# Splitting eight layer-1 weight chunks (22 to 29) ahead of time during attention, staged in the `ot` tile and kept in DRAM

A Trainium2 kernel in Tile, reviewed for correctness before it was run.

## The reference

~~~python
import jax, jax.numpy as jnp
from jax import lax
import numpy as np
D_MODEL = 1024
BATCH = 1
SEQ = 512
DEPTH = 2
HEAD_DIM = 64
N_HEADS_FOX = 8
N_HEADS_MOBA = 8
MIX_WIDTH = (N_HEADS_FOX + N_HEADS_MOBA) * HEAD_DIM
FOX_QKV_W = 3 * N_HEADS_FOX * HEAD_DIM
MOBA_QKV_W = 3 * N_HEADS_MOBA * HEAD_DIM
EVEN_IN_W = FOX_QKV_W + N_HEADS_FOX + MOBA_QKV_W + MIX_WIDTH
Q_BLOCK = 128
MOBA_BLOCK = 256
MOBA_TOPK = 3
ROPE_THETA = 500000.0
ROT_DIM = HEAD_DIM // 4
CONV_WIDTH = 31
CONV_CH = D_MODEL
NORM_EPS = 1e-6
LN_EPS = 1e-5
kernel_name = "fox_moba_conformer_hybrid"
def rms_norm(x, g):
    xf = x.astype(jnp.float32)
    y = xf * lax.rsqrt(jnp.mean(xf * xf, axis=-1, keepdims=True) + NORM_EPS)
    return (y * g.astype(jnp.float32)).astype(x.dtype)
def layer_norm(x, g, b):
    xf = x.astype(jnp.float32)
    mu = jnp.mean(xf, axis=-1, keepdims=True)
    xc = xf - mu
    y = xc * lax.rsqrt(jnp.mean(xc * xc, axis=-1, keepdims=True) + LN_EPS)
    return (y * g.astype(jnp.float32) + b.astype(jnp.float32)).astype(x.dtype)
def partial_rope(x, pos):
    half = ROT_DIM // 2
    inv_freq = ROPE_THETA ** (-jnp.arange(half, dtype=jnp.float32) / half)
    ang = pos.astype(jnp.float32)[:, None] * inv_freq[None, :]
    cos = jnp.cos(ang)[None, :, None, :]
    sin = jnp.sin(ang)[None, :, None, :]
    xf = x[..., :ROT_DIM].astype(jnp.float32)
    x1, x2 = xf[..., :half], xf[..., half:]
    rot = jnp.concatenate([x1 * cos - x2 * sin, x2 * cos + x1 * sin], axis=-1).astype(x.dtype)
    return jnp.concatenate([rot, x[..., ROT_DIM:]], axis=-1)
def fox_attention(q, k, v, logf):
    B, H, S, D = q.shape
    nqb = S // Q_BLOCK
    scale = D ** -0.5
    c = jnp.cumsum(logf, axis=-1)
    q_blocks = q.reshape(B, H, nqb, Q_BLOCK, D).transpose(2, 0, 1, 3, 4)
    c_blocks = c.reshape(B, H, nqb, Q_BLOCK).transpose(2, 0, 1, 3)
    k_pos = jnp.arange(S)
    def one_block(args):
        qb, cb, blk = args
        q_pos = blk * Q_BLOCK + jnp.arange(Q_BLOCK)
        logits = jnp.einsum('bhqd,bhkd->bhqk', qb, k).astype(jnp.float32) * scale
        logits = logits + cb[..., None] - c[:, :, None, :]
        logits = jnp.where(k_pos[None, :] <= q_pos[:, None], logits, -jnp.inf)
        p = jax.nn.softmax(logits, axis=-1)
        return jnp.einsum('bhqk,bhkd->bhqd', p.astype(v.dtype), v)
    out = lax.map(one_block, (q_blocks, c_blocks, jnp.arange(nqb)))
    return out.transpose(1, 0, 3, 2, 4).reshape(B, S, H, D)
def moba_attention(q, k, v):
    B, H, S, D = q.shape
    nqb = S // Q_BLOCK
    nblk = -(-S // MOBA_BLOCK)
    s_pad = nblk * MOBA_BLOCK
    scale = D ** -0.5
    pad = ((0, 0), (0, 0), (0, s_pad - S), (0, 0))
    kb = jnp.pad(k, pad).reshape(B, H, nblk, MOBA_BLOCK, D)
    vb = jnp.pad(v, pad).reshape(B, H, nblk, MOBA_BLOCK, D)
    kmean = jnp.mean(kb.astype(jnp.float32), axis=3)
    ksel = min(MOBA_TOPK, nblk)
    h_idx = jnp.arange(H)[:, None, None]
    blk_ids = jnp.arange(nblk)
    in_blk = jnp.arange(MOBA_BLOCK)
    def one_chunk(n):
        b = n // nqb
        q0 = (n % nqb) * Q_BLOCK
        own = q0 // MOBA_BLOCK
        qc = lax.dynamic_slice(q, (b, 0, q0, 0), (1, H, Q_BLOCK, D))[0]
        kb_b = lax.dynamic_index_in_dim(kb, b, 0, keepdims=False)
        vb_b = lax.dynamic_index_in_dim(vb, b, 0, keepdims=False)
        km_b = lax.dynamic_index_in_dim(kmean, b, 0, keepdims=False)
        gate = jnp.einsum('hqd,hnd->hqn', qc.astype(jnp.float32), km_b)
        gate = jnp.where(blk_ids[None, None, :] < own, gate, -jnp.inf)
        _, idx = lax.top_k(gate, ksel)
        valid = idx < own
        kg = kb_b[h_idx, idx]
        vg = vb_b[h_idx, idx]
        lp = jnp.einsum('hqd,hqnld->hqnl', qc, kg).astype(jnp.float32) * scale
        lp = jnp.where(valid[..., None], lp, -jnp.inf).reshape(H, Q_BLOCK, ksel * MOBA_BLOCK)
        k_own = lax.dynamic_index_in_dim(kb_b, own, 1, keepdims=False)
        v_own = lax.dynamic_index_in_dim(vb_b, own, 1, keepdims=False)
        lo = jnp.einsum('hqd,hld->hql', qc, k_own).astype(jnp.float32) * scale
        q_pos = q0 + jnp.arange(Q_BLOCK)
        key_pos = own * MOBA_BLOCK + in_blk
        lo = jnp.where(key_pos[None, :] <= q_pos[:, None], lo, -jnp.inf)
        p = jax.nn.softmax(jnp.concatenate([lp, lo], axis=-1), axis=-1)
        pp = p[..., :ksel * MOBA_BLOCK].reshape(H, Q_BLOCK, ksel, MOBA_BLOCK).astype(v.dtype)
        po = p[..., ksel * MOBA_BLOCK:].astype(v.dtype)
        return (jnp.einsum('hqnl,hqnld->hqd', pp, vg)
                + jnp.einsum('hql,hld->hqd', po, v_own))
    out = lax.map(one_chunk, jnp.arange(B * nqb))
    return out.reshape(B, nqb, H, Q_BLOCK, D).transpose(0, 1, 3, 2, 4).reshape(B, S, H, D)
def fox_moba_layer(x, norm_g, w_in, b_f, qn_fox, kn_fox, qn_moba, kn_moba, w_out):
    B, S, _ = x.shape
    h = rms_norm(x, norm_g)
    proj = h @ w_in
    fox_qkv, f_logit, moba_qkv, gate = jnp.split(
        proj, [FOX_QKV_W, FOX_QKV_W + N_HEADS_FOX, FOX_QKV_W + N_HEADS_FOX + MOBA_QKV_W], axis=-1)
    fox_qkv = fox_qkv.reshape(B, S, 3, N_HEADS_FOX, HEAD_DIM)
    qa = rms_norm(fox_qkv[:, :, 0], qn_fox)
    ka = rms_norm(fox_qkv[:, :, 1], kn_fox)
    va = fox_qkv[:, :, 2]
    logf = jax.nn.log_sigmoid((f_logit + b_f).astype(jnp.float32))
    out_a = fox_attention(qa.transpose(0, 2, 1, 3), ka.transpose(0, 2, 1, 3),
                          va.transpose(0, 2, 1, 3), logf.transpose(0, 2, 1))
    pos = jnp.arange(S)
    moba_qkv = moba_qkv.reshape(B, S, 3, N_HEADS_MOBA, HEAD_DIM)
    qb = partial_rope(rms_norm(moba_qkv[:, :, 0], qn_moba), pos)
    kb = partial_rope(rms_norm(moba_qkv[:, :, 1], kn_moba), pos)
    vb = moba_qkv[:, :, 2]
    out_b = moba_attention(qb.transpose(0, 2, 1, 3), kb.transpose(0, 2, 1, 3),
                           vb.transpose(0, 2, 1, 3))
    mix = jnp.concatenate([out_a, out_b], axis=2).reshape(B, S, MIX_WIDTH)
    return x + (mix * jax.nn.silu(gate)) @ w_out
def conformer_conv_layer(x, norm_g, w_in, conv_w, conv_b, ln_g, ln_b, w_out):
    h = rms_norm(x, norm_g)
    val, glu_gate, z = jnp.split(h @ w_in, 3, axis=-1)
    u = val * jax.nn.sigmoid(glu_gate)
    u = lax.conv_general_dilated(
        u, conv_w, window_strides=(1,), padding=((CONV_WIDTH - 1, 0),),
        dimension_numbers=('NWC', 'WIO', 'NWC'), feature_group_count=CONV_CH) + conv_b
    u = jax.nn.silu(layer_norm(u, ln_g, ln_b)) * jax.nn.silu(z)
    return x + u @ w_out
def setup_inputs(seed: int = 0) -> dict:
    key = jax.random.key(seed)
    ks = jax.random.split(key, 16)
    f32 = jnp.float32
    nrm = lambda k, shape, s: jax.random.normal(k, shape, f32) * s
    return {
        "x": jax.random.normal(ks[0], (BATCH, SEQ, D_MODEL), f32),
        "l0_norm": 1.0 + nrm(ks[1], (D_MODEL,), 0.02),
        "l0_w_in": nrm(ks[2], (D_MODEL, EVEN_IN_W), D_MODEL ** -0.5),
        "l0_b_f": jnp.linspace(2.0, 7.0, N_HEADS_FOX, dtype=f32) + nrm(ks[3], (N_HEADS_FOX,), 0.1),
        "l0_qn_fox": 1.0 + nrm(ks[4], (HEAD_DIM,), 0.02),
        "l0_kn_fox": 1.0 + nrm(ks[5], (HEAD_DIM,), 0.02),
        "l0_qn_moba": 1.0 + nrm(ks[6], (HEAD_DIM,), 0.02),
        "l0_kn_moba": 1.0 + nrm(ks[7], (HEAD_DIM,), 0.02),
        "l0_w_out": nrm(ks[8], (MIX_WIDTH, D_MODEL), MIX_WIDTH ** -0.5),
        "l1_norm": 1.0 + nrm(ks[9], (D_MODEL,), 0.02),
        "l1_w_in": nrm(ks[10], (D_MODEL, 3 * CONV_CH), D_MODEL ** -0.5),
        "l1_conv_w": nrm(ks[11], (CONV_WIDTH, 1, CONV_CH), CONV_WIDTH ** -0.5),
        "l1_conv_b": nrm(ks[12], (CONV_CH,), 0.02),
        "l1_ln_g": 1.0 + nrm(ks[13], (CONV_CH,), 0.02),
        "l1_ln_b": nrm(ks[14], (CONV_CH,), 0.02),
        "l1_w_out": nrm(ks[15], (CONV_CH, D_MODEL), CONV_CH ** -0.5),
    }
def reference(x, l0_norm, l0_w_in, l0_b_f, l0_qn_fox, l0_kn_fox, l0_qn_moba, l0_kn_moba, l0_w_out,
              l1_norm, l1_w_in, l1_conv_w, l1_conv_b, l1_ln_g, l1_ln_b, l1_w_out):
    even_params = [(l0_norm, l0_w_in, l0_b_f, l0_qn_fox, l0_kn_fox, l0_qn_moba, l0_kn_moba, l0_w_out)]
    odd_params = [(l1_norm, l1_w_in, l1_conv_w, l1_conv_b, l1_ln_g, l1_ln_b, l1_w_out)]
    for layer in range(DEPTH):
        if layer % 2 == 0:
            x = fox_moba_layer(x, *even_params[layer // 2])
        else:
            x = conformer_conv_layer(x, *odd_params[layer // 2])
    return x
_drawn_inputs = setup_inputs
def setup_inputs(seed=0):
    import zlib
    import numpy as np
    out = dict(_drawn_inputs(seed))
    spreads = {}
    factors = {'l0_norm': 8.0,
     'l0_qn_fox': 8.0,
     'l0_kn_fox': 8.0,
     'l0_qn_moba': 8.0,
     'l0_kn_moba': 8.0,
     'l1_norm': 23.429,
     'l1_conv_b': 24.31,
     'l1_ln_g': 47.5,
     'l1_ln_b': 49.117}
    for name, (base, spread) in spreads.items():
        noise = np.random.default_rng([zlib.crc32(name.encode()), seed]).standard_normal(out[name].shape)
        drawn = base * np.exp(spread * noise) if base else spread * noise
        out[name] = __import__('jax').numpy.asarray(drawn.astype(out[name].dtype))
    for name, factor in factors.items():
        out[name] = (out[name] * factor).astype(out[name].dtype)
    return out
~~~

## The kernel before

This version passed the check below.

Parts that the change does not touch are left out, as marked.

~~~python
from contextlib import ExitStack, nullcontext
from functools import partial
import concourse.bass as bass
import concourse.tile as tile
from concourse import mybir
from concourse._compat import with_exitstack
from concourse.masks import make_identity
F32 = mybir.dt.float32
F32R = mybir.dt.float32r
BF = mybir.dt.bfloat16
I32 = mybir.dt.int32
AF = mybir.ActivationFunctionType
ALU = mybir.AluOpType
AX = mybir.AxisListType
P = 128
S = 512
NT = S // P
D = 1024
KC = D // P
HD = 64
NH = 8
WIN0 = 4104
CONV = 31
NORM_EPS = 1e-6
LN_EPS = 1e-5
BIG = 1e30
WC = 256
WPAD = 260
POOLT = [10, 11, 12, 11, 10, 11]
POOLH = {(6, 0): 10, (7, 0): 10, (6, 1): 16, (7, 1): 15}
DMAS = (20, 21, 22, 23, 24, 25, 26, 27, 28, 29, 30, 31, 32, 33, 34, 35)
APARTS = 1
TMB = 6
NU = 3
MK = 4
PSPLIT = (0, 2, 3, 4, 5, 6, 8, 9, 10, 14, 16, 18)
V0 = 1
XO = 2
JO = (3, 5, 7, 7)
FL = 0
SEQ = ('20', 'c6', '21', 'c7', '30', 'n', '31')
LAG = 0
LAGA = 3
OUTW = (33, 34, 32, 35)
V6 = 3
Z6 = 8
ZK = 6
TW = (8, 16)
AQ = (4, 0, 7, 1, 0, 1, 2, 1, 3, 3, 2, 1, 6, 0)
DQ = (3, 5, 2, 0, 0, 2, 2, 2, 4, 3, 3, 5, 99)
C34 = 0
C35 = 3
def SPLIT_ENG(i, nc):
    if i in DMAS:
        return None
    return nc.gpsimd if i in PSPLIT else nc.vector
def XLO(t, nc):
    return nc.vector
CAST = (22, 26, 27, 28, 30, 31, 33, 34, 35)
PB = 4
PTB = 4
STK = 1
PTS = 3 * P
NLATE = 2
LATE1 = 0
LATE2 = 1
SIX = 2
L34 = (35,)
POS7 = 0
SP3 = 23
GLO = ()
KO = 4
KORD = (6, 0, 1, 2, 4, 5, 7, 3)
SPR = 1
WARM = 22
WARM2 = 2
HP = None
HP1 = None
WPARTS = 4
PACE = (0.6, 0.9, 0.9, 0.55)
@with_exitstack
def tile_kernel(ctx: ExitStack, tc: tile.TileContext, x, xt, w, small0, small1, l1_norm, out):
    nc = tc.nc
    V, A, G, T, SY = nc.vector, nc.scalar, nc.gpsimd, nc.tensor, nc.sync
    xr = x
    outr = out.rearrange("b s d -> (b s) d")
    consts = ctx.enter_context(tc.tile_pool(name="consts", bufs=1))
    main = ctx.enter_context(tc.tile_pool(name="main", bufs=1))
    small = ctx.enter_context(tc.tile_pool(name="small", bufs=4))
    dram = ctx.enter_context(tc.tile_pool(name="dram", bufs=1, space=bass.MemoryType.DRAM))
    ps = ctx.enter_context(tc.tile_pool(name="ps", bufs=1, space=bass.MemoryType.PSUM))
    def bank(tag, bufs):
        return ps.tile([P, 512], F32, tag=tag, name=tag, bufs=bufs)
    l1p = []
    turn = [0]
    def stbank():
        return bank("st", 1)
    def mmbank():
        turn[0] += 1
        return stbank() if l1p and turn[0] % 3 == 0 else bank("mm", 2)
    def tpbank():
        return bank("tp", 2)
# ... lines 103 to 106 left out
    def flat(pool, dt, tag, n, bufs, wide=WPAD):
        x = pool.tile([P, KC * wide], dt, tag=tag, name=tag, bufs=bufs)
        return x[:, :KC * n].rearrange("p (k n) -> p k n", k=KC)
    def w_ap(off, n, k, m):
        return bass.AP(tensor=w.tensor, offset=w.offset + off + k * n,
                       ap=[[KC * n, P], [1, m * n]])
    def load_w(off, n, parts):
        st = flat(main, F32, "wst", n, 2)
        m = KC // parts
        for k in range(0, KC, m):
            SY.dma_start(st[:, k:k + m, :].rearrange("p k n -> p (k n)"), w_ap(off, n, k, m))
        return st, n
    def split_w(w, ring, eng, parts, cast):
        (st, n), src = w
        if ring == "late":
            lo = l1p[0].tile([P, KC * WC], F32R, tag="gh", name="lo", bufs=1)
            lo = lo.rearrange("p (k n) -> p k n", k=KC)
            A.activation(lo, st, AF.Copy, scale=-1.0)
            G.dma_start(lo.bitcast(F32), st, accum_op=ALU.add)
            return None, lo
        if ring == "main":
            hi, lo = flat(main, F32R, "whi", n, 2), flat(main, F32R, "wlo", n, 2)
        else:
            hi, lo = (flat(l1p[0], F32R, "wx", n, 4, WC) for _ in range(2))
        m = KC // parts
        if cast:
            G.dma_start(hi.rearrange("p k n -> p (k n)"), w_ap(*src, 0, KC))
        for k in range(0, KC, m):
            ks = slice(k, k + m)
            if not cast:
                A.activation(hi[:, ks], st[:, ks], AF.Copy)
            if eng is None:
                A.activation(lo[:, ks], st[:, ks], AF.Copy, scale=-1.0)
            else:
                (V if eng is G and parts == 4 and k % 4 and V0 else eng).tensor_tensor(lo[:, ks], st[:, ks], hi[:, ks].bitcast(F32), op=ALU.subtract)
        if eng is None:
            G.dma_start(lo.bitcast(F32), st, accum_op=ALU.add)
        return hi, lo
    def big(name, dt=F32):
        return main.tile([P, KC, S], dt, tag="big", name=name, bufs=3)
    soon = tc.tile_pool(name="soon", bufs=1)
    so = soon.__enter__()
    attn = tc.tile_pool(name="attn", bufs=1)
    at = attn.__enter__()
    v0 = so.tile([P, 2 * KC * P], F32, name="v0")
    stk = [{(n, h): (at if b else so).tile([P, S], F32R, name=f"{n}{b}{h}")
            for n in ("q", "k", "kl") for h in range(2)} for b in range(2)]
    sqs = so.tile([P, 2, WC], F32, name="sqs")
    tab = so.tile([P, 2, NT, 4, 16], F32, name="tab")
    def small_parts(src, sizes, pool, queue=None):
        n = sum(m for _, m in sizes)
        t = pool.tile([P, n], F32, name="parts")
        (A if queue is None else queue).dma_start(t, src)
        r, o = {}, 0
        for name, m in sizes:
            r[name] = t[:, o:o + m]
            o += m
        return r
    parts0 = small_parts(small0, SIZES0, consts)
    xts = []
    for t in range(NT):
        xts.append(at.tile([P, KC, P], F32, tag="qk", name="xt", bufs=4))
    def fetch_xt(t, parts):
        m = KC // parts
        for k in range(0, KC, m):
            SY.dma_start(xts[t][:, k:k + m].rearrange("p k t -> p (k t)"),
                         xt[t, :, k * P:(k + m) * P])
    wsrc = []
    for _, _, n in CHUNKS:
        wsrc.append((wsrc[-1][0] + P * KC * wsrc[-1][1] if wsrc else 0, n))
    rings = ["main"] * 16 + ["main", "main", "x", "x"] * 3 + ["main", "main", "x", "x"] + ["late", "main", "main", "x"]
    raw, wts = {}, {}
    def fetch(i):
        if i < len(wsrc):
            raw[i] = load_w(*wsrc[i], 4 if i == 0 else 1), wsrc[i]
    def split(i):
        if i < len(wsrc):
            wts[i] = split_w(raw.pop(i), rings[i], SPLIT_ENG(i, nc), APARTS if i in DMAS else 4 if i == 0 or 17 <= i < 24 else WPARTS, i in CAST)
    fetch_xt(0, 2)
    fetch(0)
    for t in range(1, NT):
        fetch_xt(t, 1)
    xs = [at.tile([P, D], F32, tag="pt", name="xs", bufs=PTB) for _ in range(NT)]
    for t in range(NT):
        if t == XO:
            fetch(1)
        SY.dma_start(xs[t], xr[t * P:(t + 1) * P, :])
    identf = consts.tile([P, P], F32, name="identf")
    make_identity(nc, identf)
    def distance(n):
        jp = at.tile([P, S], I32, tag="p", name="jp", bufs=PB)
        G.iota(jp[:, :n], pattern=[[1, n]], base=0, channel_multiplier=-1)
        return jp[:, :n]
    mask = at.tile([P, S], BF, name="mask")
    V.memset(mask[:, :S - P], 0.0)
    V.tensor_scalar(mask[:, S - P:], distance(P), 0.0, BIG, op0=ALU.is_gt, op1=ALU.mult)
    mhalf = consts.tile([P, 32], F32, name="mhalf")
    V.memset(mhalf, -0.5)
    A.activation(small.tile([P, 1], F32, tag="vv", name="first"), mhalf[:, :1], AF.Square)
    gains = consts.tile([P, 4], F32, name="gains")
    V.tensor_copy(gains, parts0["gains"])
    rope = parts0["rope"].rearrange("p (a t d) -> p a t d", a=2, t=NT)
    grope = parts0["grope"].rearrange("p (i d) -> p i d", i=2)
    bfb = parts0["b_f"]
    ropeA, ropeB = [], []
    for i in range(2):
        a = consts.tile([P, NT, 16], F32, name=f"ropeA{i}")
        G.tensor_tensor(a, rope[:, 0], grope[:, i, None, :].to_broadcast([P, NT, 16]), op=ALU.mult)
        b = consts.tile([P, NT, 16], F32, name=f"ropeB{i}")
        for h in range(2):
            o, s = slice(8 * h, 8 * h + 8), slice(8 - 8 * h, 16 - 8 * h)
            G.tensor_tensor(b[:, :, o], rope[:, 1, :, o],
                            grope[:, i, None, s].to_broadcast([P, NT, 8]), op=ALU.mult)
        ropeA.append(a)
        ropeB.append(b)
    for h in range(2):
        for i in (2, 3):
            V.memset(gains[h * HD:h * HD + 16, i:i + 1], 1.0)
    gsc = consts.tile([P, 4], F32, name="gsc")
# ... lines 226 to 228 left out
    def rms_rstd(ss):
        v = small.tile([P, 1], F32, tag="vv", name="vv")
        V.tensor_scalar(v, ss, 1.0 / D, NORM_EPS, op0=ALU.mult, op1=ALU.add)
        r = small.tile([P, 1], F32, tag="rr", name="rr")
        G.tensor_tensor(r, v, mhalf[:, :1], op=ALU.pow)
        return r
    def to_channels(src, dhi, dlo, t):
        for half in range(2):
            pt = tpbank()
            for j in range(4):
                k = half * 4 + j
                T.transpose(pt[:, j * P:(j + 1) * P], src[:, k * P:(k + 1) * P], identf)
            ptv = pt.rearrange("p (k t) -> p k t", k=4)
            oh = dhi[:, half * 4:half * 4 + 4, t * P:(t + 1) * P]
            ol = dlo[:, half * 4:half * 4 + 4, t * P:(t + 1) * P]
            last[0] = A.activation(oh, ptv, AF.Copy)
            V.tensor_tensor(ol, ptv, oh.bitcast(F32), op=ALU.subtract)
    idle = at.tile([P, 512], BF, tag="p", name="idle", bufs=PB)
    V.memset(idle, 0.0)
# ... lines 248 to 252 left out
    rinv = consts.tile([P, NT], F32, name="rinv")
    ssx = consts.tile([P, NT], F32, name="ssx")
    rdram = dram.tile([NT, P], F32, name="rdram")
    rbc = at.tile([P, S], F32, name="rbc")
    hp = {}
    for t in range(NT):
        hn = v0[:, (t % 2) * KC * P:(t % 2 + 1) * KC * P].rearrange("p (k t) -> p k t", k=KC)
        ts = slice(t * P, (t + 1) * P)
        for h in range(2):
            ks = slice(h * 4, h * 4 + 4)
            V.tensor_tensor(hn[:, ks], xts[t][:, ks], gcol[:, ks, None].to_broadcast([P, 4, P]),
                            op=ALU.mult)
            hp[2 * t + h] = hpart = A.activation(hhi[:, ks, ts], hn[:, ks], AF.Copy)
            V.tensor_tensor(hlo[:, ks, ts], hn[:, ks], hhi[:, ks, ts].bitcast(F32),
                            op=ALU.subtract)
        if t == 0:
            with tc.issue_after(hpart.ins):
                split(0)
    for t in range(NT):
        with tc.issue_after(hp[JO[t]].ins):
            A.activation(xs[t], xs[t], AF.Square, accum_out=ssx[:, t:t + 1])
        v = small.tile([P, 1], F32, tag="vv", name="vv")
        V.tensor_scalar(v, ssx[:, t:t + 1], 1.0 / D, NORM_EPS, op0=ALU.mult, op1=ALU.add)
        G.tensor_tensor(rinv[:, t:t + 1], v, mhalf[:, :1], op=ALU.pow)
    def spread_rinv():
        pr = tpbank()
        T.transpose(pr[:NT, :P], rinv, identf)
        rt = at.tile([NT, P], F32, name="rt")
        V.tensor_scalar(rt, pr[:NT, :P], 0.5, None, op0=ALU.mult)
        SY.dma_start(rdram, rt)
        SY.dma_start(rbc, rdram.rearrange("(o t) p -> o (t p)", o=1).to_broadcast([P, S]))
    def tok_mm(po, n, ahi, alo, t, w, late=False, order=range(KC), first=True, last=True):
        whi, wlo = w
        ts = slice(t * P, (t + 1) * P)
        prods = [(a, b, k) for k in order for a, b in ((ahi, whi), (ahi, wlo), (alo, whi))]
        if late:
            prods = [(a, b, k) for a, b in ((ahi, whi), (alo, whi), (ahi, wlo)) for k in range(KC)]
        for i, (a, b, k) in enumerate(prods):
            T.matmul(po, a[:, k, ts], b[:, k, :n], start=first and i == 0,
                     stop=last and i == len(prods) - 1)
    def ch_mm(po, ahi, alo, w, ct, c0=0, n=S, ks=range(KC)):
        whi, wlo = w
        cs = slice(ct * P, (ct + 1) * P)
        for k in ks:
            a, b = ahi[:, k, c0:c0 + n], alo[:, k, c0:c0 + n]
            T.matmul(po, whi[:, k, cs], a, start=k == 0, stop=False)
            T.matmul(po, whi[:, k, cs], b, start=False, stop=False)
            T.matmul(po, wlo[:, k, cs], a, start=False, stop=k == KC - 1)
    qk = {}
    vt = {}
    zf = consts.tile([P, NT, NH], F32, name="zf")
    def qk_chunk(i, key, rope_i=None):
        w = wts.pop(i)
        raw_t = at.tile([P, NT, WC], F32, tag="qk", name="qk", bufs=4)
        ss = small.tile([P, NT, 4], F32, tag="ssq", name="ssq")
        for t in range(NT):
            po = mmbank() if i > 1 or t < 2 else sbank() if i == 0 else stbank() if t == 2 \
                else bank("o", 1)
            tok_mm(po[:, :WC], WC, hhi, hlo, t, w, i == 0)
            A.activation(raw_t[:, t, :], po[:, :WC], AF.Copy, scale=rinv[:, t:t + 1])
            sq = sqs[:, t % 2]
            A.activation(sq, po[:, :WC], AF.Square, scale=rinv[:, t:t + 1])
            V.reduce_sum(ss[:, t, :], sq.rearrange("p (h d) -> p h d", h=4), axis=AX.X)
            if t < NT - 1:
                yield
        v = small.tile([P, NT, 4], F32, tag="vq", name="vq")
        V.tensor_scalar(v, ss, 1.0 / HD, NORM_EPS, op0=ALU.mult, op1=ALU.add)
        r = small.tile([P, NT, 4], F32, tag="rq", name="rq")
        G.tensor_tensor(r, v, mhalf[:, :16].rearrange("p (t h) -> p t h", t=NT), op=ALU.pow)
        r4 = raw_t.rearrange("p t (h d) -> p t h d", h=4)
        V.tensor_tensor(r4, r4, r[:, :, :, None].to_broadcast([P, NT, 4, HD]), op=ALU.mult)
        if rope_i is not None:
            ta, tb = tab[:, 0], tab[:, 1]
            bcA = ropeA[rope_i][:, :, None, :].to_broadcast([P, NT, 4, 16])
# ... lines 327 to 332 left out
            G.tensor_tensor(r4[:, :, :, 0:16], ta, tb, op=ALU.add)
        qk[key] = raw_t
        yield
    def v_chunk(i, grp, c, n):
        w = wts.pop(i)
        if grp not in vt:
            vt[grp] = v0.rearrange("p (t d) -> p t d", t=NT) if grp == "moba" else \
                at.tile([P, NT, 512], F32, name="v")
        for t in range(NT):
            po = mmbank()
            tok_mm(po[:, :n], n, hhi, hlo, t, w)
            c0 = 0 if c == 0 else (260 if n == 260 else WC)
            m = min(n, 512 - c0)
            A.activation(vt[grp][:, t, c0:c0 + m], po[:, :m], AF.Copy, scale=rinv[:, t:t + 1])
            if m < n:
                V.tensor_scalar(zf[:, t, :], po[:, m:n], rinv[:, t:t + 1], None, op0=ALU.mult)
            if t == NT - 1 and n > m:
                forget()
            yield
    cdram = dram.tile([NH, S], F32, name="cdram")
    def forget():
        z = consts.tile([P, NT, NH], F32, name="fz")
        V.tensor_tensor(z, zf, bfb[:, None, :].to_broadcast([P, NT, NH]), op=ALU.add)
        na = consts.tile([P, NT, NH], F32, name="fna")
        V.scalar_tensor_tensor(na, z, -1.0, z, op0=ALU.mult, op1=ALU.min)
        e = consts.tile([P, NT, NH], F32, name="fe")
        A.activation(e, na, AF.Exp)
        u = consts.tile([P, NT, NH], F32, name="fu")
        V.tensor_scalar(u, e, 1.0, None, op0=ALU.add)
        ln = consts.tile([P, NT, NH], F32, name="fln")
        A.activation(ln, u, AF.Ln)
        d = consts.tile([P, NT, NH], F32, name="fd")
        V.scalar_tensor_tensor(d, u, -1.0, e, op0=ALU.add, op1=ALU.subtract)
        ru = consts.tile([P, NT, NH], F32, name="fru")
        V.reciprocal(ru, u)
        V.tensor_tensor(d, d, ru, op=ALU.mult)
        V.tensor_tensor(d, d, ln, op=ALU.subtract)
        lf = consts.tile([P, NT, NH], F32, name="lf")
        V.scalar_tensor_tensor(lf, z, 0.0, d, op0=ALU.min, op1=ALU.add)
        tri = at.tile([P, S], F32, tag="p", name="tri", bufs=PB)
# ... lines 373 to 377 left out
        ct = at.tile([NH, S], F32, tag="cb", name="ct", bufs=2)
        V.tensor_copy(ct, pc[:NH, :])
        SY.dma_start(cdram, ct)
    ot = big("ot")
    MASKE = G
    ev = [0]
# ... lines 384 to 388 left out
    def stacks(grp, pr, gi):
# ... lines 390 to 400 left out
        for h in range(2):
            n, o = halves[h], halves[1 - h]
            s = out_["q", h]
            A.activation(s[n], pq[n], AF.Copy, scale=gq[n])
            V.scalar_tensor_tensor(s[o], pq[n], gq[n], s[n].bitcast(F32), op0=ALU.mult,
                                   op1=ALU.subtract)
        pk = stbank()
        for t in range(NT):
            T.transpose(pk[:, t * P:(t + 1) * P], k[:, t, cs], identf)
        for h in range(2):
            n, o = halves[h], halves[1 - h]
            s = out_["k", h]
            A.activation(s[n], pk[n], AF.Copy, scale=gk[n])
            A.activation(s[o], pk[n], AF.Copy, scale=gk[n])
            V.scalar_tensor_tensor(out_["kl", h][n], pk[n], gk[n], s[n].bitcast(F32),
                                   op0=ALU.mult, op1=ALU.subtract)
        return out_
    def tile_of(grp, t, h, st, cb, pt, sm):
# ... lines 419 to 421 left out
        po = sbank()
        T.matmul(po[:, :wm], st["q", h][:, ts], st["k", h][:, :wm], start=True, stop=False,
                 skip_group_check=True)
        T.matmul(po[:, :wm], st["q", h][:, ts], st["kl", h][:, :wm], start=False, stop=True,
                 skip_group_check=True)
        p = at.tile([P, S], F32, tag="p", name="p", bufs=PB)
        nm = small.tile([P, 1], F32, tag="nm", name="nm")
        if cb is not None:
            MASKE.tensor_tensor(cb[:, ts], cb[:, ts], mask[:, S - P:], op=ALU.add)
            bias = cb[:, :w]
# ... lines 432 to 443 left out
        if ev[0] % 2:
            last[0] = A.activation(dst, srcv, AF.Copy)
        else:
            last[1] = V.tensor_copy(dst, srcv)
    sdram = dram.tile([NH, 2, S], F32, name="sdram")
    def spread_sums(i, sm):
        pr = tpbank()
        T.transpose(pr[:2 * NT, :P], sm.rearrange("p h t -> p (h t)"), identf)
        rt = small.tile([2 * NT, P], F32, tag="rt8", name="rt8", bufs=1)
        V.reciprocal(rt, pr[:2 * NT, :P])
        SY.dma_start(sdram[i].rearrange("h (t p) -> (h t) p", p=P), rt)
        rb = at.tile([P, S], F32, tag="rb", name="rb", bufs=1)
        for h in range(2):
            SY.dma_start(rb[h * HD:(h + 1) * HD], sdram[i, h:h + 1].to_broadcast([HD, S]))
        return rb
    def spread_last(sm):
        r = small.tile([P, 2, NT], F32, tag="sm", name="rlast")
        V.reciprocal(r, sm)
        rx = at.tile([P, NT, 2, HD], F32, tag="rb", name="rx", bufs=1)
# ... lines 463 to 471 left out
    def attention():
        for i, (grp, pr, gi, slot) in enumerate(pairs):
            if i not in sts:
                advance(need_qk[i])
                sts[i] = stacks(grp, pr, gi)
            st = sts.pop(i)
            pts, cbs = [], []
            sm = small.tile([P, 2, NT], F32, tag="sm", name="sm")
            for h in range(2):
                pts.append(at.tile([P, NT * PTS + P], F32, tag="pt", name="pt", bufs=PTB))
                cb = None
                if grp == "fox":
                    hd = 2 * pr + h
                    cb = at.tile([P, S], F32, tag="cb", name="cb", bufs=2)
                    SY.dma_start(cb, cdram[hd:hd + 1, :].to_broadcast([P, S]))
                cbs.append(cb)
            for j in range(NT):
                t = NT - 1 - j if grp == "fox" else j
                for h in range(2):
                    tile_of(grp, t, h, st, cbs[h], pts[h], sm)
                    yield
                if j == STK and i + 1 < len(pairs):
                    advance(need_qk[i + 1])
                    g2, p2, i2, _ = pairs[i + 1]
                    with tc.high_priority(HP):
                        sts[i + 1] = stacks(g2, p2, i2)
            rb = spread_sums(i, sm) if i + 1 < len(pairs) else spread_last(sm)
            advance(need_v[i])
            po = bank("o", 1)
            mm = None
            for kt in range(NT):
                for h in (1, 0):
                    hd = 2 * pr + h
                    with tc.issue_after(mm.ins) if mm else nullcontext():
                        mm = T.matmul(po[h * HD:(h + 1) * HD, kt * P:],
                                      vt[grp][:, kt, hd * HD:(hd + 1) * HD],
                                      pts[h][:, kt * (PTS + P):kt * PTS + S], start=kt == 0,
                                      stop=kt == NT - 1, skip_group_check=True)
            if i + 1 < len(pairs):
                V.tensor_tensor(ot[:, slot, :], po, rb, op=ALU.mult)
            else:
                A.activation(ot[:, slot, :], po, AF.Copy)
                V.tensor_tensor(ot[:, slot, :], ot[:, slot, :], rb, op=ALU.mult)
    graw = {}
    def gate_chunk(i, c):
        w = wts.pop(i)
        graw[c] = at.tile([P, 2, S], F32, tag="qk", name="graw", bufs=4)
        for ct in range(2):
            po = mmbank()
            ch_mm(po, hhi, hlo, w, ct)
            g = graw[c][:, ct, :]
            V.tensor_tensor(g, po, rbc, op=ALU.mult)
            e = at.tile([P, S], F32, tag="e", name="e", bufs=1)
            A.activation(e, g, AF.Tanh)
            V.scalar_tensor_tensor(g, e, 1.0, g, op0=ALU.add, op1=ALU.mult)
            yield
    def dense():
        for i, f, a in ((0, qk_chunk, (("moba", "q", 0), 0)), (1, qk_chunk, (("moba", "k", 0), 1)),
                        (2, v_chunk, ("moba", 0, WC)),
                        (3, qk_chunk, (("moba", "q", 1), 0)), (4, qk_chunk, (("moba", "k", 1), 1)),
                        (5, v_chunk, ("moba", 1, WC)),
                        (6, v_chunk, ("fox", 1, 260)), (7, qk_chunk, (("fox", "q", 0),)),
                        (8, qk_chunk, (("fox", "k", 0),)), (9, v_chunk, ("fox", 0, 260)),
                        (10, qk_chunk, (("fox", "q", 1),)), (11, qk_chunk, (("fox", "k", 1),)),
                        (12, gate_chunk, (0,)), (13, gate_chunk, (1,)), (14, gate_chunk, (2,)),
                        (15, gate_chunk, (3,))):
            fetch(i + 2)
            if i == 0:
                with tc.issue_after(hpart.ins):
                    split(i + 1)
            else:
                split(i + 1)
            if i == SPR:
                spread_rinv()
            yield from f(i, *a)
    need_qk = (8, 8, 20, 20, 36, 36, 48, 48)
    need_v = (12, 12, 24, 24, 40, 40, 40, 40)
    dn, done = dense(), 0
    def advance(n):
        nonlocal done
        while done < min(n, 64):
            next(dn, None)
            done += 1
    att = attention()
    total = 0.0
    for tl in range(64):
        with tc.high_priority(HP):
            next(att)
        total = max(total, done) + PACE[tl // 16]
        advance(int(total))
    with tc.high_priority(HP):
        next(att, None)
    advance(10 ** 6)
    mhi, mlo = big("mhi", F32R), big("mlo", F32R)
    his = []
    for k in KORD:
        V.tensor_tensor(ot[:, k, :], ot[:, k, :], graw[k // 2][:, k % 2, :], op=ALU.mult)
        with tc.issue_after(last[0].ins):
            his.append(A.activation(mhi[:, k, :], ot[:, k, :], AF.Copy))
        eng = G if k in GLO else V
        with tc.issue_after(last[1].ins):
            eng.tensor_tensor(mlo[:, k, :], ot[:, k, :], mhi[:, k, :].bitcast(F32), op=ALU.subtract)
    attn.__exit__(None, None, None)
    soon.__exit__(None, None, None)
    l1 = ctx.enter_context(tc.tile_pool(name="l1", bufs=1, reuse_waits="tile"))
    l1p.append(l1)
    x1 = l1.tile([P, NT, D], F32, name="x1")
    for t in range(NT):
        SY.dma_start(x1[:, t, :], xr[t * P:(t + 1) * P, :])
    gh = l1.tile([P, 2, D], F32, tag="gh", name="gh", bufs=1)
    grow1, hn1 = gh[:, 0], gh[:, 1]
    SY.dma_start(grow1, bc_row(l1_norm, D))
    parts1 = small_parts(small1, SIZES1, l1, SY)
    cw = parts1["conv_w"].rearrange("p (k w) -> p k w", k=KC)
    V.tensor_scalar(cw, cw, 0.5, None, op0=ALU.mult)
    cbias, lng, lnb = parts1["conv_b"], parts1["ln_g"], parts1["ln_b"]
    nhi, nlo = big("nhi", F32R), l1.tile([P, KC, S], F32R, tag="nlo", name="nlo", bufs=1)
    ssp = l1.tile([P, NT, 4], F32, name="ssp")
    def out0(i, c, t, po=None):
        if po is None:
            po = mmbank()
            tok_mm(po[:, :WC], WC, mhi, mlo, t, wts[i], order=KORD)
        xs = x1[:, t, c * WC:(c + 1) * WC]
        V.tensor_tensor(xs, po[:, :WC], xs, op=ALU.add)
        jk = l1.tile([P, WC], F32, tag="tm", name="jk", bufs=TMB)
        A.activation(jk, xs, AF.Square, accum_out=ssp[:, t, c:c + 1])
    def norm1(t):
        ss = small.tile([P, 1], F32, tag="ss", name="ss1")
# ... lines 600 to 605 left out
    PADL = 32
    OFF = PADL - (CONV - 1)
    ups = []
    for b in range(NU):
        u = l1.tile([P, PADL + S], F32, tag=f"u{b}", name=f"u{b}")
        V.memset(u[:, :PADL], 0.0)
        ups.append(u)
    stats = l1.tile([P, NT, 4, 6], F32, name="stats")
    def glu(ct, wv, wg, pv, pg, n0, n, mid=None):
# ... lines 615 to 621 left out
        sg = l1.tile([P, S], F32, tag="sg", name="sg", bufs=2)
# ... lines 623 to 625 left out
    def conv_steps(ct, acc, pacc, n0, n):
# ... lines 627 to 637 left out
        def astep(i):
            v, w = tap(i)
            if i == nv:
                A.activation(pacc[:, o], v, AF.Copy, scale=w)
                return
            tm = l1.tile([P, S], F32, tag="tm", name="tm", bufs=TMB)
            return (A.activation(tm[:, :n], v, AF.Copy, scale=w),
                    G.tensor_tensor(pacc[:, o], pacc[:, o], tm[:, :n], op=ALU.add))
        return ([partial(vstep, i) for i in range(nv)],
                [partial(astep, i) for i in range(nv, CONV)])
    def conv_final(acc, pacc, n0, n):
        o = slice(n0, n0 + n)
        return lambda: V.tensor_tensor(pacc[:, o], acc[:, o], pacc[:, o], op=ALU.add)
    def conv(ct, acc, pacc, n0, n):
        v, a = conv_steps(ct, acc, pacc, n0, n)
        v[0]()
        a[0]()
        for f in v[1:] + a[1:]:
            f()
        last[3] = conv_final(acc, pacc, n0, n)()
    def conv_out(ct, pacc, t0=0, n=NT):
        pt = tpbank()
        for t in range(t0, t0 + n):
            last[1] = T.transpose(pt[:, t * P:(t + 1) * P], pacc[:, t * P:(t + 1) * P], identf)
        if ct >= KC - NLATE:
            for t in range(t0, t0 + n):
                V.bn_stats(stats[:, t, ct - 4, :], pt[:, t * P:(t + 1) * P])
        A.activation(ctok[:, t0:t0 + n, ct * P:(ct + 1) * P],
                     pt[:, t0 * P:(t0 + n) * P].rearrange("p (t c) -> p t c", t=n), AF.Copy)
        if ct in (3, 5):
            for t in range(t0, t0 + n):
                V.bn_stats(stats[:, t, ct // 5, :], ctok[:, t, 4 * (ct // 5) * P:(ct + 1) * P])
    def new_pacc():
        return l1.tile([P, S], F32, tag="pacc", name="pacc", bufs=3)
    nf, nsp = [18], [17]
    def ahead(n):
        while nsp[0] < n:
            split(nsp[0])
            nsp[0] += 1
            fetch(nf[0])
            nf[0] += 1
    with tc.issue_after(his[-2].ins):
        ahead(18)
        A.activation(small.tile([P, 1], F32, tag="vv", name="first"), mhalf[:, :1], AF.Silu)
    pos = [mmbank() if i < 3 else sbank() for i in range(KO)]
    for k in KORD:
        for t in range(KO):
            tok_mm(pos[t][:, :WC], WC, mhi, mlo, t, wts[16], order=(k,),
                   first=k == KORD[0], last=k == KORD[-1])
    for t in range(NT):
        out0(16, 0, t, pos[t] if t < KO else None)
    ahead(20)
    for t in range(NT):
        out0(17, 1, t)
    ahead(22)
    HT = S // 2
    ctok = main.tile([P, NT, D], F32, tag="big", name="ctok", bufs=3)
    zs = big("zs")
    def z_unit(i, ct):
        po = mmbank()
        ch_mm(po, nhi, nlo, wts[i], ct % 2)
        A.activation(zs[:, ct, :], po, AF.Silu)
    def z_chunk(i, c):
        for j in range(2):
            z_unit(i, 2 * c + j)
    def last0(t, banks, cs=(2, 3)):
        for c, po in zip(cs, banks):
            tok_mm(po[:, :WC], WC, mhi, mlo, t, wts[16 + c], order=KORD)
            out0(16 + c, c, t, po)
    with tc.manual_schedule(engines={T.engine}):
# ... lines 708 to 720 left out
        last0(3, [pg1], (2,))
        glu(0, wts[20], wts[21], pv0, pg0, 0, HT)
        last0(3, [pv1], (3,))
        norm1_t(2)
        norm1(3)
        conv(0, accs[0], paccs[0], 0, HT)
        glu(1, wts[20], wts[21], pv1, pg1, 0, HT, lambda: norm1_t(3))
        with tc.issue_after(last[0].ins):
            ahead(24)
        glu(0, wts[20], wts[21], pv0, pg0, HT, HT)
        conv(1, accs[1], paccs[1], 0, HT)
        glu(1, wts[20], wts[21], pv1, pg1, HT, HT)
        turn[0] = 0
    ahead(26)
# ... lines 735 to 737 left out
    for c in range(1, 4):
        i = 20 + 2 * c
        for j in range(2):
            glu(2 * c + j, wts[i], wts[i + 1], mmbank(), mmbank(), 0, S)
        ahead(i + 6)
        for j in range(2):
# ... lines 744 to 749 left out
    mv = l1.tile([P, NT, 2], F32, name="mv")
    vv = l1.tile([P, NT], F32, name="lnv")
    rs = l1.tile([P, NT], F32, name="lnr")
# ... lines 753 to 759 left out
    def norm_cols(h, c):
        cs = slice(c * D // 2, (c + 1) * D // 2)
        for t in (2 * h, 2 * h + 1):
            V.tensor_scalar(ctok[:, t, cs], ctok[:, t, cs], mv[:, t, 0:1], rs[:, t:t + 1],
                            op0=ALU.subtract, op1=ALU.mult)
    pts_, cs_, cp = {}, {}, [None]
    def ng_t(h, p):
# ... lines 767 to 772 left out
    def ng_s(h, k):
        pt = pts_[h, k // 2]
        if k % 2 == 0:
            cp[0] = l1.tile([P, 2, HT], F32, tag="sg", name="c", bufs=2)
# ... lines 777 to 782 left out
    def ng_u(h, k):
        A.activation(uhi[h][:, k, :], cs_[h, k], AF.Copy)
    def ng_l(h, k):
        V.tensor_tensor(ulo[h][:, k, :], cs_.pop((h, k)), uhi[h][:, k, :].bitcast(F32),
                        op=ALU.subtract)
    def out1_add(c, t, po):
        xs = x1[:, t, c * WC:(c + 1) * WC]
        V.tensor_tensor(xs, po[:, :WC], xs, op=ALU.add)
        SY.dma_start(outr[t * P:(t + 1) * P, c * WC:(c + 1) * WC], xs)
    def out1_mm(c, t, po, order=range(KC)):
        h = t // 2
        tok_mm(po[:, :WC], WC, uhi[h], ulo[h], t % 2, wts[OUTW[c]], order=order,
               first=0 in order, last=KC - 1 in order)
    late = (KC - 2, KC - 1)
    ends = {ct: (sbank(), new_pacc()) for ct in late}
    ahead(33)
    (v6, a6), (v7, a7) = (conv_steps(ct, *ends[ct], 0, HT) for ct in late)
    for i in range(max(len(v6), len(v7) + LAG)):
        j = i - LAG
        for f in v6[i:i + 1] + (v7[j:j + 1] if j >= 0 else []):
            f()
    taps = []
    for i in range(max(len(a6), len(a7) + LAGA)):
        j = i - LAGA
        for f in a6[i:i + 1] + (a7[j:j + 1] if j >= 0 else []):
            taps.append(f())
    for ct in late:
        conv_final(*ends[ct], 0, HT)()
# ... lines 811 to 818 left out
    fins = [conv_final(*ends[ct], HT, HT) for ct in late]
    n = max(len(v6), len(v7))
    for i in range(n):
        vsteps += v6[i:i + 1] + v7[i:i + 1]
        if i == min(len(v6) - 1 + FL, n - 1):
            vsteps.append(fins[0])
    vsteps.append(fins[1])
    asteps = a6 + a7
    def cv(n):
# ... lines 828 to 835 left out
    def na():
        ca(next(aq))
    def nd():
        cv(next(dq))
    def z_mm(i, ct, po=None, ks=range(KC)):
        if po is None:
            po = mmbank()
        ch_mm(po, nhi, nlo, wts[i], ct % 2, ks=ks)
        return po
    def z_act(ct, po):
        A.activation(zs[:, ct, :], po, AF.Silu)
    u0 = l1.tile([P, 2, KC, HT], F32R, tag="nlo", name="u0", bufs=1)
    uhi = [u0[:, 0], l1.tile([P, KC, HT], F32R, tag="wx", name="uhi", bufs=4)]
    ulo = [u0[:, 1], l1.tile([P, KC, HT], F32R, tag="wx", name="ulo", bufs=4)]
    engs = {e.engine for e in (T, V, A, G)}
    with tc.manual_schedule(engines=engs):
# ... lines 852 to 870 left out
        for p in range(4):
# ... lines 872 to 886 left out
            if p == C34:
                hi = main.tile([P, KC, WC], F32R, tag="big", name="hi", bufs=3)
                G.dma_start(hi.rearrange("p k n -> p (k n)"), w_ap(*wsrc[32], 0, KC))
                wts[32] = hi, wts[32][1]
            if p in (1, 2):
                ng_t(0, p + 1)
# ... lines 893 to 900 left out
        def unit(c, t, f=None):
            po = mmbank()
            out1_mm(c, t, po)
            return lambda: out1_add(c, t, po)
        turn[0] = 0
        u = None
# ... lines 907 to 922 left out
        for k in range(4):
# ... lines 924 to 926 left out
            ng_l(1, k)
            if k == 1 and u:
                u()
        units = [(c, 2 + t) for c in range(2) for t in range(2)]
# ... lines 931 to 947 left out
_Q, _M, _G = 0, 1544, 3080
CHUNKS = [("l0_w_in", c, n) for c, n in (
    (_M, WC), (_M + 512, WC), (_M + 1024, WC), (_M + WC, WC), (_M + 512 + WC, WC),
    (_M + 1024 + WC, WC), (_Q + 1024 + 260, 260), (_Q, WC), (_Q + 512, WC), (_Q + 1024, 260),
    (_Q + WC, WC), (_Q + 512 + WC, WC),
    (_G, WC), (_G + WC, WC), (_G + 2 * WC, WC), (_G + 3 * WC, WC))]
# ... lines 954 to 968 left out
def _layout(inputs):
# ... lines 970 to 975 left out
    parts = {
        "l0_norm": by_channel(a["l0_norm"]),
        "gains": np.stack([np.concatenate([a[n], a[n]]) for n in qk], 1),
        "grope": np.tile(np.concatenate([a[n][:16] for n in qk[2:]])[None], (P, 1)),
        "b_f": np.tile(a["l0_b_f"][None], (P, 1)),
# ... lines 981 to 995 left out
def kernel(**inputs):
# ... lines 997 to 1002 left out
    for name, a in _layout(inputs).items():
        arrays[f"in_{name}_dram"] = a
        args.append(nc.dram_tensor(f"in_{name}_dram", a.shape, _mybir.dt.from_np(a.dtype),
                                   kind="ExternalInput").ap())
    args.append(nc.dram_tensor("out_0_dram", (1, S, D), _mybir.dt.float32, kind="ExternalOutput").ap())
# ... lines 1008 to 1012 left out
~~~

## The change

The change moves the high/low float32r split of weight chunks 22 to 29 out of the busy convolution layer and into the attention phase. Sixteen half-chunk jobs, paced by the dense-work counter, load raw weights into parts of `ot`, split them there, and store both halves to DRAM tiles `pre{i}`. Layer 1 then loads ready-made `whi`/`wlo` or `wx` tiles by DMA through `load_parts`. This takes ScalarE and GpSimd work out of the later phase, where those engines carry part of the convolution.

~~~diff
--- before.py
+++ after.py
@@ -58,8 +58,10 @@
     return nc.vector
 CAST = (22, 26, 27, 28, 30, 31, 33, 34, 35)
 PB = 4
 PTB = 4
+PRE = range(22, 30)
+JOBS = (8, 10, 13, 15, 18, 20, 23, 25, 28, 30, 33, 35, 38, 40, 43, 45)
 STK = 1
 PTS = 3 * P
 NLATE = 2
 LATE1 = 0
@@ -176,12 +178,24 @@
         wsrc.append((wsrc[-1][0] + P * KC * wsrc[-1][1] if wsrc else 0, n))
     rings = ["main"] * 16 + ["main", "main", "x", "x"] * 3 + ["main", "main", "x", "x"] + ["late", "main", "main", "x"]
     raw, wts = {}, {}
     def fetch(i):
-        if i < len(wsrc):
+        if i < len(wsrc) and i not in PRE:
             raw[i] = load_w(*wsrc[i], 4 if i == 0 else 1), wsrc[i]
+    pre = {i: dram.tile([2, P, KC * WC], F32, name=f"pre{i}") for i in PRE}
+    def load_parts(i):
+        pool, tags, bufs, wide = (main, ("whi", "wlo"), 2, WPAD) if rings[i] == "main" else \
+            (l1p[0], ("wx", "wx"), 4, WC)
+        r = []
+        for j in range(2):
+            x = flat(pool, F32R, tags[j], WC, bufs, wide)
+            SY.dma_start(x.bitcast(F32).rearrange("p k n -> p (k n)"), pre[i][j])
+            r.append(x)
+        return r
     def split(i):
-        if i < len(wsrc):
+        if i in PRE:
+            wts[i] = load_parts(i)
+        elif i < len(wsrc):
             wts[i] = split_w(raw.pop(i), rings[i], SPLIT_ENG(i, nc), APARTS if i in DMAS else 4 if i == 0 or 17 <= i < 24 else WPARTS, i in CAST)
     fetch_xt(0, 2)
     fetch(0)
     for t in range(1, NT):
@@ -524,8 +538,29 @@
             e = at.tile([P, S], F32, tag="e", name="e", bufs=1)
             A.activation(e, g, AF.Tanh)
             V.scalar_tensor_tensor(g, e, 1.0, g, op0=ALU.add, op1=ALU.mult)
             yield
+    H = KC * WC // 2
+    def job(j):
+        i, half = PRE[j // 2], j % 2
+        early = j < len(JOBS) // 2
+        b = 4 * (j % 2) if early else 0
+        st, hi = (ot[:, b + o:b + o + 2].rearrange("p a n -> p (a n)") for o in (0, 2))
+        SY.dma_start(st, w_ap(*wsrc[i], half * KC // 2, KC // 2))
+        yield
+        for q in range(0, H, S):
+            A.activation(hi[:, q:q + S].bitcast(F32R), st[:, q:q + S], AF.Copy)
+            (V if early else G).tensor_tensor(st[:, q:q + S].bitcast(F32R), st[:, q:q + S],
+                                              hi[:, q:q + S], op=ALU.subtract)
+        yield
+        for o, x in enumerate((hi, st)):
+            (SY if early else G).dma_start(pre[i][o][:, half * H:(half + 1) * H], x)
+        yield
+    jobs = []
+    for j, u in enumerate(JOBS):
+        g = job(j)
+        jobs += [(u, g), (u + 2, g), (u + 3, g)]
+    jobs.sort(key=lambda x: x[0])
     def dense():
         for i, f, a in ((0, qk_chunk, (("moba", "q", 0), 0)), (1, qk_chunk, (("moba", "k", 0), 1)),
                         (2, v_chunk, ("moba", 0, WC)),
                         (3, qk_chunk, (("moba", "q", 1), 0)), (4, qk_chunk, (("moba", "k", 1), 1)),
@@ -551,8 +586,10 @@
         nonlocal done
         while done < min(n, 64):
             next(dn, None)
             done += 1
+            while jobs and jobs[0][0] <= done:
+                next(jobs.pop(0)[1])
     att = attention()
     total = 0.0
     for tl in range(64):
         with tc.high_priority(HP):
@@ -668,15 +705,17 @@
             for t in range(t0, t0 + n):
                 V.bn_stats(stats[:, t, ct // 5, :], ctok[:, t, 4 * (ct // 5) * P:(ct + 1) * P])
     def new_pacc():
         return l1.tile([P, S], F32, tag="pacc", name="pacc", bufs=3)
-    nf, nsp = [18], [17]
+    nsp = [17]
+    nf = [i for i in range(18, len(wsrc)) if i not in PRE]
     def ahead(n):
         while nsp[0] < n:
-            split(nsp[0])
+            i = nsp[0]
+            split(i)
             nsp[0] += 1
-            fetch(nf[0])
-            nf[0] += 1
+            if nf and (i not in PRE or i == PRE[0]):
+                fetch(nf.pop(0))
     with tc.issue_after(his[-2].ins):
         ahead(18)
         A.activation(small.tile([P, 1], F32, tag="vv", name="first"), mhalf[:, :1], AF.Silu)
     pos = [mmbank() if i < 3 else sbank() for i in range(KO)]
~~~

## The check

The check is the build for the chip, then a run in the instruction-level simulator with its race detector on. The run must end, and the outputs must be finite and agree with the reference within bounds. The ways it can end:

A. it passes
B. a data race: two accesses to the same memory (SBUF, PSUM or DRAM) that nothing orders, a PSUM bank conflict among them
C. a semaphore race: a wait that different increments can meet, or an increment or clear that is not ordered with a wait and can change what the wait sees
D. deadlock or hang: instructions wait on each other for ever, whether the build finds the cycle, the simulator stops, or the run times out
E. NaN or inf turns up in an output or on the way
F. wrong values: finite, but they differ from the reference by more than the check allows
G. a read of memory that was never written or still holds another tile's data, or an access out of bounds
H. the build refuses the kernel: no space, an operand or instruction that the hardware rules do not allow, or a check of the builder such as low-precision accumulation
I. the chip stops the program with an error

## The review, before the run

**Scratch lifetime inside `ot` (highest risk).** Each job has three steps, at counter values u, u+2 and u+3: load `st`, split in place, store `hi` and `st`. Early jobs alternate base 0 and 4. Every late job has base 0: `b = 4 * (j % 2) if early else 0`. So jobs 8 to 15 all use `st` = slots 0-1 and `hi` = slots 2-3.

- Job 8 has u=28, so its steps are at 28, 30 and 31. Job 9 has u=30, so its steps are at 30, 32 and 33.
- After the stable sort by u, the order is: 28 load 8, 30 split 8, **30 load 9, 31 store 8**, 32 split 9, 33 store 9.
- Job 9's `SY.dma_start(st, ...)` therefore replaces job 8's low part before job 8 stores it.
- Tile keeps this program order faithfully, so there is no race. `pre[26][1]`, first half, receives the raw weights of the second half.
- The same happens for the pairs 33/35, 38/40 and 43/45. The low part of k=0..3 is wrong in chunks 26, 27, 28 and 29.
- A raw weight is about 1/32, while a true low part is only a rounding residue. `ch_mm` adds `wlo` times the activations, so those columns of the value, gate and z projections carry an error of the order of the result itself.
- The boundary 33/33 is safe: store 9 was appended before load 10.

**`ot` against the attention results.** Gating multiplies `ot[:, k]` by `graw[k // 2][:, k % 2]`, and the gate chunks are in column order. Fox must therefore own slots 0-3 and moba slots 4-7. The `pairs` list is not shown, but `need_qk` and `need_v` put moba first.

- Pair 0 finishes when `next(att)` runs at tl=8. By then the counter is 8 + 8·0.6 = 12.8, so 12.
- Job 1 uses slots 4-7 at 10, 12 and 13, so pair 0's result lands in `st` between its split and its store.
- Job 3 loads slots 4-5 at 15, wiping pair 0's output. Jobs 5 and 7 do so again up to 28, after pair 1 has written too.
- At the far end, pair 4 (first fox) writes its result at tl=40 with the counter at 46. Job 15 loads at 45, splits at 47 and stores at 48 in slots 0-3. That destroys another attention result.

Nothing in the code orders scratch use by slot ownership. The counter alone decides, and these numbers do not fit. The place that deserves the least trust is the pair `JOBS` and `b`.

**Checked and found safe.**
- Generator steps: three yields and three `next` calls per job. The last is at 48 and the counter reaches 64, so all stores are issued.
- Shapes: H = 8·256/2 = 1024, which equals two slots of 512. The loop over q runs 0 and 512, in bounds. `pre` rows are 2048 wide.
- DRAM ordering: `pre` comes from a tile pool, so the later `SY` loads wait for the `SY` or `G` stores.
- `ahead`: fetches are 18 to 21, then 30 at i=21, 31 at i=22, 32 at i=30. At most two `wst` tiles are live against two buffers.
- Every `raw.pop(i)` has a matching fetch. PRE indices never reach it.
- Ring slots in `load_parts` match the old tags, widths and buffer counts. `whi`, `wlo` and `wx` are each written in full.
- Dtypes: the split rounds through `.bitcast(F32R)` views. The reload is a plain F32-to-F32 copy, so HWDGE needs no cast. The kernel before already wrote an F32R tile by DMA through an F32 bitcast.
- In-place `st - hi` on the same view is elementwise with identical patterns.
- No PSUM bank is newly used. GpSimd touches only SBUF here.
- Uninitialised reads: the stores read bytes that some instruction has written, even if the wrong ones. The wrong data is finite weights or attention outputs, so NaN is unlikely.

**Chances.** A 3%, B 3%, C 1%, D 3%, E 1%, F 84%, G 1%, H 3%, I 1%.

Forecast: F

## The result

The version gave wrong values.

~~~text
output 0 (1, 512, 1024): relative error 8.836e+01 (under 2e-2 is asked for); farthest at (0, 197, 536): 312865.34375 for 64.00755310058594
~~~

## Why

The jobs borrow `ot` as scratch by the counter `done` alone. Tile keeps the order in which the code emits accesses to `ot`, so every overlap becomes a well-ordered overwrite: no race, only wrong data. Two overlaps can be counted out.

**Jobs against each other.** `jobs += [(u, g), (u + 2, g), (u + 3, g)]` gives job 8 (u=28) the steps 28, 30, 31 and job 9 (u=30) the steps 30, 32, 33. `b = 4 * (j % 2) if early else 0` puts both `st` views in slots 0-1. Job 9 loads at 30 and job 8 stores `st` at 31. The first half of `pre[26][1]` therefore holds raw weights. Pairs 10/11, 12/13 and 14/15 do the same to chunks 27, 28 and 29.

**Jobs against attention.** Gating with `graw[k // 2][:, k % 2]`, with gate chunks in column order, makes slots 0-3 fox and 4-7 moba. `need_qk` puts pairs 0 and 1 on moba heads 0-3 (slots 4-5) and pairs 4 and 5 on fox heads 0-3 (slots 0-1). These are exactly the `st` slots of base 4 and base 0.

- Pair 0 writes at tl=8 with the counter at 12. Job 1 splits at 12 and stores at 13, so part of `pre[22][1]` becomes attention output.
- `advance(need_qk[i + 1])` lifts the counter to 20 at tl=12. Pair 1 writes at tl=16 with the counter at 22. Job 5 splits at 22 and stores at 23, so part of `pre[24][1]` is hit likewise.
- The counter is lifted to 36 at tl=28 and stands at 46 when pair 4 writes at tl=40. Job 15 loads at 45 and splits at 47, so it splits pair 4's result as if it were weights of chunk 29. Its split then leaves only the low residue in that `ot` slot.
- Pair 0 is wiped by later base-4 jobs (3, 5 and 7), and pair 1 by job 7.

**Size of the error (an estimate, not run).** Raw weights in a low part give an error of about the size of the result. The message says `relative error 8.836e+01`. Attention outputs are about 8 in size, where weights are about 1/32. Chunk 29 lies among the z chunks, which layer norm does not follow. Replacing two of its eight k blocks raises z about 128 times on a quarter of the channels, so the output grows about 64 times (128 times the square root of a quarter). That comes far closer to the printed relative error than the first overlap does.

**Repair.** None is shown. One that the counts support, not run, is `b = 0` for every job, `JOBS = range(8, 40, 2)`, and steps `(u, g), (u + 1, g), (u + 2, g)`. Each store then precedes the next load at the same key, because the sort is stable and the earlier job was appended first. Slots 4-7 are never borrowed, and the last store falls at 40, before pair 4 writes at 46. That spacing alone would leave base 4 colliding with pairs 0 and 1. Alternating the base for late jobs alone would wipe moba results.

`load_parts`, `fetch`, `ahead` and the `pre` tiles have no part in these overlaps.

**Not settled.** No run separates the overlaps, so their shares are estimates. `pairs` and the layer-1 part of `CHUNKS` are left out, so slots and chunk roles are deduced from the visible uses. Whether the reload path is otherwise right has no run behind it.

## On a chip

The chip would give the same kind of wrong result with no error raised, because each overwrite is properly ordered and merely comes at the wrong place in the program. This rests on the code; no run on a chip is shown.

## The review in hindsight

The forecast was right, and the deciding step was writing each job's three counter values next to the slots that `b` selects, then asking what `att` writes into `ot` between them. Both overlaps were found that way.

The main flaw is one of weight rather than direction. The review led with the raw low parts, whose error it put at "of the order of the result itself", and that cannot give a relative error of 88. For pair 4 it said that job 15 "destroys another attention result". It had the numbers 45, 46 and 47 in hand, but did not follow the data the other way: the pair's result sits in `st` when job 15 splits it, and goes to DRAM as weights of chunk 29. `need_qk` shows that pair 4 is two of fox heads 0-3, hence slot 0 or 1, which is `st`.

Its "pair 1 has written too" was right but not counted. The jump to 20 from `advance(need_qk[i + 1])` puts that write at 22, inside job 5, so it also reaches `pre[24][1]`.

## What to carry to other kernels

When a change borrows a live tile as scratch for staged jobs, list each job's load, use and store steps with the slots they touch, and check both the next job's load and the tile's real writer against that list. Include every place that moves the counter, forced advances as well as the pace. Dependency tracking keeps the emitted order and so can hide the mistake: it may show up as nothing but wrong values. Follow each collision in both directions, since the owner's data can leak into the borrower's result as well as being lost.
